# A change to a kernel

A Trainium2 kernel in Tile for eight cores. Each change is traced through the code before it is run; then its result is given, and at the end why.

## The inputs

From the reference program:

~~~python
D_MODEL = 1024
BATCH = 1
SEQ = 2048
DEPTH = 1
EPS = 1e-6
CONV_WIDTH = 4
MIX_WIDTH = 2 * D_MODEL
ATT_HEAD_DIM = 64
ATT_WIDTH = MIX_WIDTH // 4
ATT_HEADS = ATT_WIDTH // ATT_HEAD_DIM
Q_BLOCK = 128
SSD_HEAD_DIM = 64
SSD_WIDTH = MIX_WIDTH // 2
SSD_HEADS = SSD_WIDTH // SSD_HEAD_DIM
SSD_GROUPS = 2
SSD_STATE = 128
SSD_CHUNK = 128
SSD_CONV_DIM = SSD_WIDTH + 2 * SSD_GROUPS * SSD_STATE
DT_MIN = 0.001
DT_MAX = 0.1
LRU_WIDTH = MIX_WIDTH // 4
LRU_BLOCKS = 8
LRU_BLOCK_DIM = LRU_WIDTH // LRU_BLOCKS
LRU_C = 8.0
IN_SIZES = (ATT_WIDTH, ATT_WIDTH, ATT_WIDTH, ATT_WIDTH, ATT_HEADS,
            SSD_WIDTH, SSD_CONV_DIM, SSD_HEADS,
            LRU_WIDTH, LRU_WIDTH)
D_IN = sum(IN_SIZES)
kernel_name = 'hymba_fox_ssd_rglru_hybrid'
~~~

The reference program's inputs, by name, type and shape, before any split over the cores:

~~~text
x: bfloat16 [1, 2048, 1024]
norm_g: bfloat16 [1, 1024]
w_in: bfloat16 [1, 1024, 5656]
q_norm_g: bfloat16 [1, 64]
k_norm_g: bfloat16 [1, 64]
forget_b: bfloat16 [1, 8]
ssd_conv_w: bfloat16 [1, 4, 1536]
ssd_conv_b: bfloat16 [1, 1536]
ssd_dt_bias: bfloat16 [1, 16]
ssd_a_log: bfloat16 [1, 16]
ssd_d: bfloat16 [1, 16]
ssd_norm_g: bfloat16 [1, 1024]
lru_conv_w: bfloat16 [1, 4, 512]
lru_conv_b: bfloat16 [1, 512]
lru_w_a: bfloat16 [1, 8, 64, 64]
lru_b_a: bfloat16 [1, 512]
lru_w_x: bfloat16 [1, 8, 64, 64]
lru_b_x: bfloat16 [1, 512]
lru_lambda: bfloat16 [1, 512]
w_out: bfloat16 [1, 2048, 1024]
~~~

## The kernel

This version passes the check below.

~~~python
import math
import concourse.bass as bass
from concourse import mybir
from concourse.libnrt import PhysicalAddress, get_dma_mask_from_physical, logical_to_physical_core_id
AF = mybir.ActivationFunctionType
ALU = mybir.AluOpType
AX = mybir.AxisListType
BF = mybir.dt.bfloat16
F32 = mybir.dt.float32
GROUPS = [list(range(8))]
NEG = -30000.0
C_Q, C_K, C_V, C_ZA, C_F = 0, 512, 1024, 1536, 2048
C_ZS, C_XS, C_BC, C_DT, C_XL, C_ZL = 2056, 3080, 4104, 4616, 4632, 5144
def input_shard_spec():
    s = ("core_a", "core_b", "hbm")
    return {
        "forget_b": (None, s),
        "ssd_dt_bias": (None, s),
        "ssd_a_log": (None, s),
        "ssd_d": (None, s),
        "lru_conv_w": (None, None, s),
        "lru_conv_b": (None, s),
        "lru_w_a": (None, s, None, None),
        "lru_b_a": (None, s),
        "lru_w_x": (None, s, None, None),
        "lru_b_x": (None, s),
        "lru_lambda": (None, s),
    }
def kernel(tc, ins, outs):
    nc = tc.nc
    out = outs[0][0]
    from contextlib import ExitStack
    with ExitStack() as es:
        sb = es.enter_context(tc.sbuf_pool(name="sb", bufs=1))
        wk = es.enter_context(tc.sbuf_pool(name="wk", bufs=2))
        psG = es.enter_context(tc.psum_pool(name="psG", bufs=4))
        psS = es.enter_context(tc.psum_pool(name="psS", bufs=3))
        psV = es.enter_context(tc.psum_pool(name="psV", bufs=1))
        def gps(dt=F32):
            return psG.tile([128, 512 if dt == F32 else 1024], dt, name="g")
        def bcast(ap, shape):
            return ap.to_broadcast(shape)
        nosync = mybir.DependencyInfo(mybir.DependencyClass.NoSync, mybir.DependencyReason.DATA)
        sync = mybir.DependencyInfo(mybir.DependencyClass.Sync, mybir.DependencyReason.DATA)
        phase = {"gate": None, "ops": []}
        def act(out, in_, func, **kw):
            i = nc.scalar.activation(out=out, in_=in_, func=func, **kw)
            if func in (AF.Exp, AF.Ln, AF.Silu, AF.Tanh):
                if phase["gate"] is not None:
                    tc.add_manual_dep(i.ins, phase["gate"].ins.name, nosync, reason="table phase")
                phase["ops"].append(i)
            return i
        def table_gate(func):
            g = nc.scalar.preload_act_table_set(func)
            for o in phase["ops"]:
                tc.add_manual_dep(g.ins, o.ins.name, nosync, reason="table phase")
            phase["gate"], phase["ops"] = g, []
        table_gate("natural_log_exp_and_others")
        pid = nc.sync.partition_id()
        x_sb = sb.tile([128, 2, 1024], BF, name="x_sb")
        for t in range(2):
            for ph in range(2):
                nc.sync.dma_start(
                    out=x_sb[ph * 64:(ph + 1) * 64, t, :],
                    in_=ins["x"][0][bass.ds(pid * 64 + (t * 2 + ph) * 512, 64), :],
                )
        g_bc = sb.tile([128, 1024], BF, name="g_bc", tag="g_bc")
        nc.scalar.dma_start(out=g_bc[:], in_=ins["norm_g"][0:1, :].to_broadcast([128, 1024]))
        w_in = ins["w_in"][0].rearrange("(k p) c -> p k c", p=128)
        vlast = [None]
        def load_w(name, segs, width, after=None):
            w = sb.tile([128, 8, width], BF, name=name, tag=name)
            o = 0
            for base, n in segs:
                d = nc.sync.dma_start(out=w[:, :, o:o + n], in_=w_in[:, :, bass.ds(pid * n + base, n)])
                if after is not None:
                    tc.add_manual_dep(d.ins, after.ins.name, sync, reason="load order")
                o += n
            return w
        dma = nc.sync.dma_start
        def col(ap):
            return ap[:, :].rearrange("o c -> c o")
        cwT = ins["ssd_conv_w"][0].rearrange("k c -> c k")
        cbT = ins["ssd_conv_b"][:, :].rearrange("o c -> c o")
        small = lambda n, w, dt=BF: sb.tile([128, w], dt, name=n)
        W0 = load_w("W0", [(C_Q, 64), (C_K, 64)], 128)
        qkg = small("qkg", 1)
        dma(out=qkg[0:64, :], in_=col(ins["q_norm_g"]))
        dma(out=qkg[64:128, :], in_=col(ins["k_norm_g"]))
        WV = load_w("WV", [(C_V, 64), (C_F, 1), (C_DT, 2)], 67)
        b3 = small("b3", 3)
        dma(out=b3[:, 0:1], in_=ins["forget_b"][:, :].to_broadcast([128, 1]))
        dma(out=b3[:, 1:3], in_=ins["ssd_dt_bias"][:, :].to_broadcast([128, 2]))
        al = small("al", 2)
        dma(out=al[:], in_=ins["ssd_a_log"][:, :].to_broadcast([128, 2]))
        lam = small("lam", 1)
        dma(out=lam[64:128, :], in_=col(ins["lru_lambda"]))
        W2 = load_w("W2", [(C_BC, 64), (C_XL, 64)], 128)
        cw2 = small("cw2", 5)
        dma(out=cw2[0:64, 0:4], in_=cwT[bass.ds(pid * 64 + 1024, 64), :])
        dma(out=cw2[0:64, 4:5], in_=cbT[bass.ds(pid * 64 + 1024, 64), :])
        dma(out=cw2[64:128, 0:4], in_=ins["lru_conv_w"][0].rearrange("k c -> c k"))
        dma(out=cw2[64:128, 4:5], in_=col(ins["lru_conv_b"]))
        Wg = small("Wg", 128)
        dma(out=Wg[64:128, 0:64], in_=ins["lru_w_x"][0, 0])
        dma(out=Wg[64:128, 64:128], in_=ins["lru_w_a"][0, 0])
        bg = small("bg", 1)
        dma(out=bg[0:64, :], in_=col(ins["lru_b_x"]))
        dma(out=bg[64:128, :], in_=col(ins["lru_b_a"]))
        W1 = load_w("W1", [(C_XS, 128)], 128)
        cw1 = small("cw1", 5)
        dma(out=cw1[:, 0:4], in_=cwT[bass.ds(pid * 128, 128), :])
        dma(out=cw1[:, 4:5], in_=cbT[bass.ds(pid * 128, 128), :])
        dsk = small("dsk", 1)
        for h in range(2):
            dma(out=dsk[h * 64:(h + 1) * 64, :], in_=ins["ssd_d"][:, h:h + 1].to_broadcast([64, 1]))
        ng = small("ng", 8)
        dma(out=ng[:], in_=ins["ssd_norm_g"][0].rearrange("(r p) -> p r", p=128))
        def tri(name, keep, fill, base_val, mult, step, op):
            t = sb.tile([128, 128], BF, name=name)
            nc.gpsimd.memset(t[:], keep)
            nc.gpsimd.affine_select(out=t[:], in_=t[:], compare_op=op, fill=fill, base=base_val,
                                    pattern=[[step, 128]], channel_multiplier=mult)
            return t
        ident = tri("ident", 1.0, 0.0, 0, 1, -1, ALU.is_equal)
        qa = sb.tile([128, 2048], BF, name="qa")
        ka = sb.tile([128, 2048], BF, name="ka")
        vo = sb.tile([128, 16, 128], BF, name="vo")
        raw2 = sb.tile([128, 4 + 2048], BF, name="raw2", tag="raw2")
        raw1 = sb.tile([128, 4 + 2048], BF, name="raw1", tag="raw1")
        cpad = sb.tile([128, 16, 70], BF, name="cpad")
        wpad = [sb.tile([128, 4, 70], BF, name=f"wpad{i}") for i in range(2)]
        ones = sb.tile([128, 128], BF, name="ones")
        on512 = sb.tile([128, 128], BF, name="on512")
        blk = sb.tile([128, 128], BF, name="blk")
        onesf = sb.tile([128, 16], F32, name="onesf")
        fp = sb.tile([128, 2, 16], F32, name="fp")
        vm = nc.vector.memset
        vm(blk[:], 0.0)
        vm(blk[0:64, 0:64], 1.0 / 64)
        vm(blk[64:128, 64:128], 1.0 / 64)
        ONE2 = 1.0019378662109375
        vm(ones[:].bitcast(F32), ONE2)
        vm(on512[:], 0.25 / 512)
        vm(qa[64:69, :].bitcast(F32), ONE2)
        vm(cpad[:].rearrange("p c j -> p (c j)").bitcast(F32), ONE2)
        for i in range(2):
            vm(wpad[i][:].rearrange("p c j -> p (c j)").bitcast(F32), ONE2)
        vm(vo[:].bitcast(F32)[:, :, 32:64], ONE2)
        vm(raw2[:, 0:4], 0.0)
        vm(raw1[:, 0:4], 0.0)
        vm(Wg[0:64, :], 0.0)
        vm(onesf[:], 1.0)
        vm(fp[:, 1, 0:1], 0.0)
        ss = sb.tile([128, 2], F32, name="ss")
        rs = sb.tile([128, 2], F32, name="rs")
        xps = []
        for t in range(2):
            junk = wk.tile([128, 1024], BF, name="junk", tag="w2a")
            nc.scalar.activation(out=junk[:], in_=x_sb[:, t, :], func=AF.Square, accum_out=ss[:, t:t + 1])
            act(rs[:, t:t + 1], ss[:, t:t + 1], AF.Ln, scale=1.0 / 1024, bias=1e-6)
            act(rs[:, t:t + 1], rs[:, t:t + 1], AF.Exp, scale=-0.5)
            u = wk.tile([128, 1024], BF, name="u", tag="w2b")
            pt = gps(BF)
            for hh in range(2):
                sl = slice(hh * 512, (hh + 1) * 512)
                st = nc.vector.scalar_tensor_tensor(out=u[:, sl], in0=x_sb[:, t, sl], scalar=rs[:, t:t + 1],
                                               in1=g_bc[:, sl], op0=ALU.mult, op1=ALU.mult)
                if t == 1 and hh == 0:
                    tc.add_manual_dep(st.ins, xcopy.ins.name, nosync, reason="first piece first")
                for k in range(hh * 4, hh * 4 + 4):
                    nc.tensor.transpose(out=pt[:, k * 128:(k + 1) * 128], in_=u[:, k * 128:(k + 1) * 128],
                                        identity=ident[:])
            for ph in range(2):
                xp = sb.tile([128, 8, 64], BF, name=f"xp{t}{ph}", tag=f"xp{t}{ph}")
                src = pt[:].rearrange("p (k a i) -> p k a i", k=8, a=2)[:, :, ph, :]
                if ph == 0:
                    xcopy = nc.vector.tensor_copy(out=xp[:], in_=src)
                else:
                    nc.scalar.copy(out=xp[:], in_=src)
                xps.append(xp)
        uu = [sb.tile([128, 8, 8, 64], BF, name=f"uT{p}", tag="U", bufs=4) for p in range(4)]
        with tc.collective(replica_groups=GROUPS, shared_outs=[t[:] for t in uu], sems=4) as cc:
            incs = [cc.remote_dma_broadcast_einops(uu[p][:], xps[p][:], remote_sem=cc.sems[p],
                                                   repeat="R p k i -> S p k R i") for p in range(4)]
            for p in range(4):
                cc.wait_inc(cc.sems[p], incs[p], acquire=[uu[p][:]])
        uT = [t[:].rearrange("p k r i -> p k (r i)") for t in uu]
        R = slice(64, 128)
        tri_le = tri("tri_le", 1.0, 0.0, 0, -1, 1, ALU.is_ge)
        tri_gt = tri("tri_gt", 1.0, 0.0, 0, 1, -1, ALU.is_gt)
        maskS = tri("maskS", 0.0, NEG, 0, 1, -1, ALU.is_ge)
        maskT = tri("maskT", 0.0, NEG, 0, -1, 1, ALU.is_ge)
        qkgs = sb.tile([128, 1], F32, name="qkgs")
        pts = nc.gpsimd.tensor_scalar
        def pmul(o, i, c):
            pts(out=o, in0=i, scalar1=c, scalar2=1.0, op0=ALU.mult, op1=ALU.mult)
        pmul(qkgs[0:64, :], qkg[0:64, :], 0.125)
        pmul(qkgs[64:128, :], qkg[64:128, :], 1.0)
        cf2 = sb.tile([128, 5], F32, name="cf2")
        cf1 = sb.tile([128, 5], F32, name="cf1")
        nc.gpsimd.tensor_copy(out=cf2[:], in_=cw2[:])
        nc.gpsimd.tensor_copy(out=cf1[:], in_=cw1[:])
        cd2 = sb.tile([128, 4, 128], BF, name="cd2")
        sp4 = sb.tile([128, 2], F32, name="sp4")
        t_ab = sb.tile([128, 4], F32, name="t_ab")
        bgh = sb.tile([128, 1], F32, name="bgh")
        aexp = sb.tile([128, 2], F32, name="aexp")
        diagD = sb.tile([128, 128], BF, name="diagD")
        ngf = sb.tile([128, 8], F32, name="ngf")
        dskf = sb.tile([128, 1], F32, name="dskf")
        def late_params():
            act(t_ab[R, 0:1], lam[R, :], AF.Abs)
            act(t_ab[R, 1:2], t_ab[R, 0:1], AF.Exp, scale=-1.0)
            act(t_ab[R, 2:3], t_ab[R, 1:2], AF.Ln, bias=1.0)
            act(aexp[:], al[:], AF.Exp)
            pts(out=t_ab[R, 3:4], in0=lam[R, :], scalar1=-1.0, scalar2=0.0, op0=ALU.mult, op1=ALU.max)
            nc.gpsimd.tensor_tensor(out=t_ab[R, 3:4], in0=t_ab[R, 3:4], in1=t_ab[R, 2:3], op=ALU.add)
            pmul(sp4[R, 0:1], t_ab[R, 3:4], 4.0)
            pmul(sp4[R, 1:2], t_ab[R, 3:4], -4.0)
            pmul(aexp[:], aexp[:], -1.0)
        def later_params():
            for cd, cf in ((cd2, cf2),):
                for j in range(4):
                    pts(out=cd[:, j, :], in0=ident[:], scalar1=cf[:, j:j + 1], scalar2=1.0, op0=ALU.mult, op1=ALU.mult)
            pmul(bgh[:], bg[:], 0.5)
            pmul(dskf[:], dsk[:], 1.0)
            pmul(ngf[:], ng[:], 0.5)
            pts(out=diagD[:], in0=ident[:], scalar1=dskf[:], scalar2=1.0, op0=ALU.mult, op1=ALU.mult)
        post = [sb.tile([128, 1024], BF, name=f"post{h}") for h in range(2)]
        xsS = sb.tile([128, 2048], BF, name="xsS")
        szA = sb.tile([128, 2048], BF, name="szA")
        szS = sb.tile([128, 2048], BF, name="szS")
        z3 = sb.tile([128, 16, 3], F32, name="z3")
        def proj(W, b):
            ps = gps()
            for k in range(8):
                nc.tensor.matmul(ps[:], lhsT=W[:, k, :], rhs=uT[b][:, k, :], start=(k == 0), stop=(k == 7))
            return ps
        def rawproj(W, raw, b):
            ps = proj(W, b)
            nc.scalar.copy(out=raw[:, 4 + b * 512:4 + (b + 1) * 512], in_=ps[:])
        def xs_conv(b):
            ps = proj(W1, b)
            c0 = 4 + b * 512
            nc.scalar.copy(out=raw1[:, c0:c0 + 512], in_=ps[:])
            acc = wk.tile([128, 512], F32, name="acc", tag="w2a")
            nc.scalar.activation(out=acc[:], in_=ps[:], func=AF.Identity, scale=cf1[:, 3:4], bias=cf1[:, 4:5])
            for j in (1, 2, 3):
                nc.vector.scalar_tensor_tensor(out=(xsS[:, b * 512:(b + 1) * 512] if j == 3 else acc[:]),
                                               in0=raw1[:, c0 - j:c0 - j + 512], scalar=cf1[:, 3 - j:4 - j],
                                               in1=acc[:], op0=ALU.mult, op1=ALU.add)
        def conv(raw, cd, b):
            ps = gps()
            c0 = 4 + b * 512
            for j in range(4):
                nc.tensor.matmul(ps[:], lhsT=cd[:, 3 - j, :], rhs=raw[:, c0 - j:c0 - j + 512], start=(j == 0),
                                 stop=(j == 3))
            return ps
        qk_t = {}
        def qk_proj(b):
            ps = proj(W0, b)
            bs = slice(b * 512, (b + 1) * 512)
            sq = wk.tile([128, 512], BF, name="sq", tag="w1b")
            nc.scalar.activation(out=sq[:], in_=ps[:], func=AF.Square)
            qk_t[b] = ps, sq
        def qk_norm(b):
            ps, sq = qk_t[b]
            bs = slice(b * 512, (b + 1) * 512)
            p2 = gps()
            nc.tensor.matmul(p2[:], lhsT=blk[:], rhs=sq[:], start=True, stop=True)
            rq = wk.tile([128, 512], F32, name="rq", tag="w2b")
            act(rq[:], p2[:], AF.Ln, bias=1e-6)
            act(rq[:], rq[:], AF.Exp, scale=-0.5)
            nc.vector.scalar_tensor_tensor(out=qa[0:64, bs], in0=ps[0:64, :], scalar=qkgs[0:64, :], in1=rq[0:64, :],
                                           op0=ALU.mult, op1=ALU.mult)
            nc.vector.scalar_tensor_tensor(out=ka[0:64, bs], in0=ps[R, :], scalar=qkgs[R, :], in1=rq[R, :],
                                           op0=ALU.mult, op1=ALU.mult)
        def v_proj(b):
            ps = gps()
            pv = ps[:, 0:268].rearrange("p (t c) -> p t c", t=4)
            for t in range(4):
                for k in range(8):
                    nc.tensor.matmul(pv[:, t, :], lhsT=uT[b][:, k, t * 128:(t + 1) * 128], rhs=WV[:, k, :],
                                     start=(k == 0), stop=(k == 7))
            vlast[0] = nc.scalar.copy(out=vo[:, b * 4:(b + 1) * 4, 0:64], in_=pv[:, :, 0:64])
            nc.vector.tensor_tensor(out=z3[:, b * 4:(b + 1) * 4, :], in0=pv[:, :, 64:67],
                                    in1=b3[:].unsqueeze(1).to_broadcast([128, 4, 3]), op=ALU.add)
        for b in range(4):
            qk_proj(b)
            v_proj(b)
            qk_norm(b)
            if b == 1:
                late_params()
                rawproj(W2, raw2, 0)
                xs_conv(0)
                W4 = load_w("W4", [(C_ZA, 64), (C_ZL, 64)], 128, after=vlast[0])
                W3 = load_w("W3", [(C_ZS, 128)], 128)
        rawproj(W2, raw2, 1)
        xs_conv(1)
        nc.vector.tensor_scalar(out=z3[:, :, 0:1], in0=z3[:, :, 0:1], scalar1=-1.0, scalar2=None, op0=ALU.mult)
        e3 = sb.tile([128, 16, 3], F32, name="e3")
        act(e3[:], z3[:], AF.Abs)
        act(e3[:], e3[:], AF.Exp, scale=-1.0)
        act(e3[:], e3[:], AF.Ln, bias=1.0)
        sp3 = sb.tile([128, 16, 3], F32, name="sp3")
        nc.vector.scalar_tensor_tensor(out=sp3[:], in0=z3[:], scalar=0.0, in1=e3[:], op0=ALU.max, op1=ALU.add)
        adt = sb.tile([128, 16, 2], BF, name="adt")
        nc.vector.tensor_tensor(out=adt[:], in0=sp3[:, :, 1:3], in1=aexp[:].unsqueeze(1).to_broadcast([128, 16, 2]),
                                op=ALU.mult)
        adf = adt[:].rearrange("p c h -> p (c h)")
        adx = sb.tile([128, 16, 2, 64], BF, name="adx")
        nc.gpsimd.tensor_copy(out=adx[:], in_=adt[:].unsqueeze(3).to_broadcast([128, 16, 2, 64]))
        segs = []
        for b in range(4):
            seg = sb.tile([128, 4, 2, 128], BF, name="seg", tag="seg", bufs=2)
            nc.gpsimd.tensor_tensor(out=seg[:].rearrange("p c h s -> p (c h) s"),
                                    in0=tri_gt[:].unsqueeze(1).to_broadcast([128, 8, 128]),
                                    in1=adf[:, b * 8:(b + 1) * 8].unsqueeze(2).to_broadcast([128, 8, 128]),
                                    op=ALU.mult)
            segs.append(seg)
        def split(dst_hi, dst_lo, src, tmp):
            nc.vector.tensor_copy(out=dst_hi, in_=src)
            nc.vector.tensor_tensor(out=tmp, in0=src, in1=dst_hi, op=ALU.subtract)
            nc.vector.tensor_copy(out=dst_lo, in_=tmp)
        nc.vector.tensor_copy(out=fp[:, 0, :], in_=sp3[:, :, 0])
        nc.vector.tensor_tensor_scan(out=fp[:, 1, 1:16], data0=onesf[:, 0:15], data1=fp[:, 0, 0:15], initial=0.0,
                                     op0=ALU.mult, op1=ALU.add)
        fh = sb.tile([128, 2, 16], BF, name="fh")
        fl = sb.tile([128, 2, 16], BF, name="fl")
        ft = sb.tile([128, 2, 16], F32, name="ft")
        split(fh[:], fl[:], fp[:], ft[:])
        pc = gps()
        nc.tensor.matmul(pc[:, 0:16], lhsT=tri_le[:], rhs=fh[:, 0, :], start=True, stop=False)
        nc.tensor.matmul(pc[:, 0:16], lhsT=tri_le[:], rhs=fl[:, 0, :], start=False, stop=False)
        nc.tensor.matmul(pc[:, 0:16], lhsT=ones[:], rhs=fh[:, 1, :], start=False, stop=False)
        nc.tensor.matmul(pc[:, 0:16], lhsT=ones[:], rhs=fl[:, 1, :], start=False, stop=True)
        c1 = sb.tile([128, 16], F32, name="c1")
        c2 = sb.tile([128, 16], F32, name="c2")
        nc.vector.tensor_copy(out=c1[:], in_=pc[:, 0:16])
        nc.vector.tensor_copy(out=cpad[:, :, 66], in_=c1[:])
        nc.vector.tensor_tensor(out=c2[:], in0=c1[:], in1=cpad[:, :, 66], op=ALU.subtract)
        nc.vector.tensor_copy(out=cpad[:, :, 67], in_=c2[:])
        nc.vector.tensor_tensor(out=c1[:], in0=c2[:], in1=cpad[:, :, 67], op=ALU.subtract)
        nc.vector.tensor_copy(out=cpad[:, :, 68], in_=c1[:])
        for b in range(4):
            pr = gps()
            for t in range(4):
                nc.tensor.matmul(pr[0:69, t * 128:(t + 1) * 128], lhsT=cpad[:, b * 4 + t, 0:69], rhs=ident[:],
                                 start=True, stop=True)
            nc.scalar.copy(out=ka[64:69, b * 512:(b + 1) * 512], in_=pr[64:69, :])
        pd = gps()
        nc.tensor.matmul(pd[:, 0:32], lhsT=tri_gt[:], rhs=adf, start=True, stop=True)
        nc.tensor.matmul(pd[:, 32:64], lhsT=ones[:], rhs=adf, start=True, stop=True)
        dec = sb.tile([128, 2, 16, 2], F32, name="dec")
        act(dec[:].rearrange("p a c h -> p (a c h)"), pd[:, 0:64], AF.Exp)
        dtd = sb.tile([128, 16, 2], F32, name="dtd")
        nc.vector.tensor_tensor(out=dtd[:], in0=sp3[:, :, 1:3], in1=dec[:, 0], op=ALU.mult)
        mxs = {}
        def att_max(b, ts):
            if b not in mxs:
                mxs[b] = wk.tile([128, 4, 4], F32, name="mx"), wk.tile([128, 4], F32, name="nw")
                if b < 3:
                    nc.vector.memset(mxs[b][0][:], -3.0e38)
            mx, nw = mxs[b]
            for t in ts:
                q0 = (b * 4 + t) * 128
                for j in range(b + 1):
                    w = 512 if j < b else (t + 1) * 128
                    ps = psS.tile([128, 512], F32, name="s")
                    nc.tensor.matmul(ps[:, 0:w], lhsT=qa[0:69, q0:q0 + 128], rhs=ka[0:69, j * 512:j * 512 + w],
                                     start=True, stop=(j < b), skip_group_check=True)
                    if j == b:
                        nc.tensor.matmul(ps[:, w - 128:w], lhsT=ident[:], rhs=maskS[:], start=False, stop=True,
                                         skip_group_check=True)
                    nc.vector.tensor_reduce(out=mx[:, t, j:j + 1], in_=ps[:, 0:w], axis=AX.X, op=ALU.max)
            if ts[-1] != 3:
                return
            nc.vector.tensor_reduce(out=nw[:], in_=mx[:], axis=AX.X, op=ALU.max, negate=True)
            wp = wpad[b % 2]
            nc.vector.tensor_scalar(out=nw[:], in0=nw[:], scalar1=2.0, scalar2=None, op0=ALU.add)
            nc.vector.tensor_copy(out=wp[:, :, 64], in_=nw[:])
            nc.vector.tensor_tensor(out=wp[:, :, 65], in0=nw[:], in1=wp[:, :, 64], op=ALU.subtract)
            pw = gps()
            for t in range(4):
                nc.tensor.matmul(pw[0:69, t * 128:(t + 1) * 128], lhsT=wp[:, t, 0:69], rhs=ident[:], start=True, stop=True)
            nc.scalar.copy(out=qa[64:66, b * 512:(b + 1) * 512], in_=pw[64:66, :])
        E = sb.tile([128, 2048], BF, name="E")
        sE = sb.tile([128, 16, 2, 128], BF, name="sE", tag="sE")
        def decay(b):
            pe = gps()
            for c in range(4):
                nc.tensor.matmul(pe[:, c * 128:(c + 1) * 128],
                                 lhsT=adx[:, b * 4 + c].rearrange("p h e -> p (h e)"),
                                 rhs=tri_le[:], start=True, stop=True)
            act(E[:, b * 512:(b + 1) * 512], pe[:], AF.Exp)
            for i in range(2):
                pg = gps()
                for j in range(4):
                    nc.tensor.matmul(pg[:, j * 128:(j + 1) * 128], lhsT=segs[b][:, i * 2 + j // 2, j % 2, :], rhs=tri_le[:],
                                     start=True, stop=True)
                cc0 = b * 4 + i * 2
                act(sE[:, cc0:cc0 + 2].rearrange("p c h s -> p (c h s)"), pg[:], AF.Exp)
        rawproj(W2, raw2, 2)
        xs_conv(2)
        decay(0)
        att_max(0, (0, 1, 2, 3))
        rawproj(W2, raw2, 3)
        xs_conv(3)
        decay(1)
        att_max(1, (0, 1, 2, 3))
        decay(2)
        att_max(2, (0, 1, 2, 3))
        decay(3)
        later_params()
        table_gate("silu_and_others")
        tr = [sb.tile([128, 1024], F32, name=f"tr{h}") for h in range(2)]
        th = [sb.tile([128, 1024], F32, name=f"th{h}") for h in range(2)]
        ixc = [sb.tile([128, 1024], BF, name=f"ixc{h}") for h in range(2)]
        pgrp = nc.sync.snap(pid // 4)
        BC = sb.tile([128, 2, 2048], BF, name="BC", tag="BC")
        BT, CT = BC[:, 0, :], BC[:, 1, :]
        def bc_proj(b):
            h, a = divmod(b, 2)
            cs = slice(a * 512, (a + 1) * 512)
            bs = slice(b * 512, (b + 1) * 512)
            ps = conv(raw2, cd2, b)
            act(post[h][0:64, cs], ps[0:64, :], AF.Silu, bias=cf2[0:64, 4:5])
            nc.scalar.activation(out=post[h][R, cs], in_=ps[R, :], func=AF.Identity, bias=cf2[R, 4:5])
        bc_last = [None]
        def bc_exchange():
            e = sb.tile([128, 8, 1024], BF, name="ev", tag="ev")
            with tc.collective(replica_groups=GROUPS, shared_outs=[e[:]], sems=4) as cc:
                for b in range(4):
                    h, a = divmod(b, 2)
                    bc_proj(b)
                    cs = slice(a * 512, (a + 1) * 512)
                    dst = e[h * 64:(h + 1) * 64, :, cs]
                    inc = cc.remote_dma_broadcast_einops(dst, post[h][0:64, cs], remote_sem=cc.sems[b],
                                                         repeat="R p f -> S p R f")
                    cc.wait_inc(cc.sems[b], inc, acquire=[dst])
            for h in range(2):
                hs = slice(h * 1024, (h + 1) * 1024)
                eh = e[h * 64:(h + 1) * 64]
                for j in range(2):
                    js = slice(j * 64, (j + 1) * 64)
                    nc.sync.dma_start(out=BT[js, hs], in_=eh[:, bass.ds(pgrp * 2 + j, 1), :])
                    bc_last[0] = nc.sync.dma_start(out=CT[js, hs], in_=eh[:, bass.ds(pgrp * 2 + 4 + j, 1), :])
        def lru_gates(b):
            h, a = divmod(b, 2)
            cs = slice(a * 512, (a + 1) * 512)
            gp = psV.tile([128, 512], F32, name="pv")
            nc.tensor.matmul(gp[:], lhsT=Wg[:], rhs=post[h][:, cs], start=True, stop=True)
            ti = wk.tile([128, 512], BF, name="ti", tag="w1b")
            act(ti[R, :], gp[0:64, :], AF.Tanh, scale=0.5, bias=bgh[0:64, :])
            act(tr[h][R, cs], gp[R, :], AF.Tanh, scale=0.5, bias=bgh[R, :])
            act(th[h][R, cs], tr[h][R, cs], AF.Tanh, scale=sp4[R, 0:1], bias=sp4[R, 0:1])
            nc.vector.scalar_tensor_tensor(out=ixc[h][R, cs], in0=ti[R, :], scalar=1.0, in1=post[h][R, cs],
                                           op0=ALU.add, op1=ALU.mult)
        def xs_silu(b):
            bs = slice(b * 512, (b + 1) * 512)
            act(xsS[:, bs], xsS[:, bs], AF.Silu)
        def z_proj(W, dst, b):
            ps = proj(W, b)
            t = wk.tile([128, 512], BF, name="zt", tag="w1a")
            act(t[:], ps[:], AF.Tanh, scale=0.5)
            nc.vector.scalar_tensor_tensor(out=dst[:, b * 512:(b + 1) * 512], in0=t[:], scalar=1.0, in1=ps[:],
                                           op0=ALU.add, op1=ALU.mult)
        Sall = sb.tile([128, 17, 128], BF, name="Sall", tag="raw1")
        nc.gpsimd.memset(Sall[:, 0, :], 0.0)
        xpad = [sb.tile([128, 4, 2, 128], BF, name=f"xpad{i}") for i in range(2)]
        for i in range(2):
            nc.gpsimd.memset(xpad[i][:], 0.0)
        mixS = [sb.tile([128, 8, 2, 64], BF, name=f"mixS{h}", tag=f"xp0{h}") for h in range(2)]
        mixA = [sb.tile([128, 8, 2, 64], BF, name=f"mixA{h}", tag=f"xp1{h}") for h in range(2)]
        recvS = [sb.tile([128, 8, 128], BF, name=f"recvS{h}", tag=("W2", "W1")[h]) for h in range(2)]
        recvA = [sb.tile([128, 8, 128], BF, name=f"recvA{h}", tag=("W4", "W3")[h]) for h in range(2)]
        ssd_t = {}
        def ssd_a(b):
            c4 = slice(b * 4, (b + 1) * 4)
            pcb = psS.tile([128, 512], F32, name="s")
            for c in range(4):
                cc_ = slice((b * 4 + c) * 128, (b * 4 + c + 1) * 128)
                nc.tensor.matmul(pcb[:, c * 128:(c + 1) * 128], lhsT=BT[:, cc_], rhs=CT[:, cc_], start=True, stop=True)
            CB = wk.tile([128, 4, 128], BF, name="CB", tag="w1b")
            nc.vector.tensor_tensor(out=CB[:], in0=pcb[:].rearrange("p (c l) -> p c l", c=4),
                                    in1=tri_le[:].unsqueeze(1).to_broadcast([128, 4, 128]), op=ALU.mult)
            M = wk.tile([128, 4, 2, 128], BF, name="M")
            for hh in range(2):
                nc.vector.tensor_tensor(out=M[:, :, hh, :], in0=sE[:, c4, hh, :], in1=CB[:], op=ALU.mult)
            ptx = psS.tile([128, 1024], BF, name="s")
            for c in range(4):
                cc_ = slice((b * 4 + c) * 128, (b * 4 + c + 1) * 128)
                nc.tensor.transpose(out=ptx[:, c * 128:(c + 1) * 128], in_=xsS[:, cc_], identity=ident[:])
                nc.tensor.transpose(out=ptx[:, 512 + c * 128:512 + (c + 1) * 128], in_=BT[:, cc_], identity=ident[:])
            Bt = wk.tile([128, 4, 128], BF, name="Bt")
            nc.scalar.copy(out=Bt[:].rearrange("p c n -> p (c n)"), in_=ptx[:, 512:1024])
            px = ptx[:, 0:512].rearrange("p (c h e) -> p c h e", c=4, h=2)
            xp_ = xpad[b % 2]
            for hh in range(2):
                nc.vector.tensor_tensor(out=xp_[:, :, hh, hh * 64:(hh + 1) * 64], in0=px[:, :, hh, :],
                                        in1=sp3[:, c4, 1 + hh].unsqueeze(2).to_broadcast([128, 4, 64]), op=ALU.mult)
            xd = wk.tile([128, 4, 2, 64], BF, name="xd")
            nc.vector.tensor_tensor(out=xd[:], in0=px, in1=dtd[:, c4, :].unsqueeze(3).to_broadcast([128, 4, 2, 64]),
                                    op=ALU.mult)
            ssd_t[b] = (M, Bt, xp_, xd)
        def ssd_b(b):
            h, a = divmod(b, 2)
            bs = slice(b * 512, (b + 1) * 512)
            M, Bt, xp_, xd = ssd_t[b]
            pst = gps()
            for c in range(4):
                nc.tensor.matmul(pst[:, c * 128:(c + 1) * 128], lhsT=Bt[:, c, :],
                                 rhs=xd[:, c].rearrange("p h e -> p (h e)"), start=True, stop=True)
            for c in range(4):
                cg = b * 4 + c
                for hh in range(2):
                    e = slice(hh * 64, (hh + 1) * 64)
                    nc.vector.scalar_tensor_tensor(out=Sall[:, cg + 1, e], in0=Sall[:, cg, e],
                                                   scalar=dec[:, 1, cg, hh:hh + 1],
                                                   in1=pst[:, c * 128 + hh * 64:c * 128 + (hh + 1) * 64],
                                                   op0=ALU.mult, op1=ALU.add)
            po = gps()
            for c in range(4):
                cg = b * 4 + c
                nc.tensor.matmul(po[:, c * 128:(c + 1) * 128], lhsT=Sall[:, cg, :], rhs=CT[:, cg * 128:(cg + 1) * 128],
                                 start=True, stop=True)
            t1 = wk.tile([128, 512], F32, name="t1")
            nc.vector.tensor_tensor(out=t1[:], in0=po[:], in1=E[:, bs], op=ALU.mult)
            py = gps()
            for c in range(4):
                cg = b * 4 + c
                o = py[:, c * 128:(c + 1) * 128]
                nc.tensor.matmul(o, lhsT=diagD[:], rhs=xsS[:, cg * 128:(cg + 1) * 128], start=True, stop=False)
                for hh in range(2):
                    nc.tensor.matmul(o, lhsT=xp_[:, c, hh, :], rhs=M[:, c, hh, :], start=False, stop=(hh == 1))
            t2 = wk.tile([128, 512], BF, name="t2")
            nc.vector.tensor_tensor(out=t2[:], in0=py[:], in1=t1[:], op=ALU.add)
            nc.vector.tensor_tensor(out=mixS[h][:, :, a, :], in0=t2[:].rearrange("p (s i) -> p s i", s=8),
                                    in1=szS[:, bs].rearrange("p (s i) -> p s i", s=8), op=ALU.mult)
        lprev = sb.tile([128, 1], F32, name="lprev")
        def lru_a(h):
            av, m2 = tr[h], th[h]
            act(av[R, :], tr[h][R, :], AF.Exp, scale=sp4[R, 1:2], bias=sp4[R, 1:2])
            a2 = sb.tile([128, 1024], F32, name="a2", tag="raw2")
            nc.gpsimd.tensor_tensor(out=a2[R, :], in0=av[R, :], in1=av[R, :], op=ALU.mult)
            nc.vector.scalar_tensor_tensor(out=m2[R, :], in0=a2[R, :], scalar=1.0, in1=m2[R, :],
                                           op0=ALU.add, op1=ALU.mult)
        def lru_b(h):
            m2 = th[h]
            act(m2[R, :], m2[R, :], AF.Ln, bias=1e-18)
            act(m2[R, :], m2[R, :], AF.Exp, scale=0.5, bias=-math.log(4.0))
            if h == 0:
                nc.vector.memset(m2[R, 0:1], 0.25)
            nc.vector.tensor_tensor(out=m2[R, :], in0=m2[R, :], in1=ixc[h][R, :], op=ALU.mult)
        def lru_c(h):
            hs = slice(h * 1024, (h + 1) * 1024)
            hv = sb.tile([128, 1024], F32, name="hv", tag="raw2")
            nc.vector.tensor_tensor_scan(out=hv[R, :], data0=tr[h][R, :], data1=th[h][R, :],
                                         initial=(0.0 if h == 0 else lprev[R, :]), op0=ALU.mult, op1=ALU.add)
            if h == 0:
                nc.vector.tensor_copy(out=lprev[R, :], in_=hv[R, 1023:1024])
            nc.vector.tensor_tensor(out=mixA[h][R].rearrange("p s a i -> p a s i"),
                                    in0=hv[R, :].rearrange("p (a s i) -> p a s i", a=2, s=8),
                                    in1=szA[R, hs].rearrange("p (a s i) -> p a s i", a=2, s=8), op=ALU.mult)
        att_t = {}
        def att(b, k0=0, k1=None, pool=None):
            if k0 == 0:
                att_t[b] = psV.tile([128, 512], F32, name="pv") if pool is None else gps()
            pv = att_t[b]
            n = 4 * b + 4
            for kt in range(k0, n if k1 is None else k1):
                q0 = max(0, kt - 4 * b) * 128
                ps = psS.tile([128, 512], F32, name="s")
                diag = kt >= 4 * b
                nc.tensor.matmul(ps[:, q0:512], lhsT=ka[0:69, kt * 128:(kt + 1) * 128],
                                 rhs=qa[0:69, b * 512 + q0:(b + 1) * 512], start=True, stop=not diag,
                                 skip_group_check=True)
                if diag:
                    nc.tensor.matmul(ps[:, q0:q0 + 128], lhsT=ident[:], rhs=maskT[:], start=False, stop=True,
                                     skip_group_check=True)
                P = wk.tile([128, 512], BF, name="P", bufs=3)
                act(P[:, q0:512], ps[:, q0:512], AF.Exp)
                nc.tensor.matmul(pv[:, q0:512], lhsT=vo[:, kt, :], rhs=P[:, q0:512], start=(kt == 0),
                                 stop=(kt == n - 1), skip_group_check=True)
        def att_out(b, keep):
            pv = att_t[b]
            bs = slice(b * 512, (b + 1) * 512)
            rl = wk.tile([128, 512], F32, name="rl")
            if keep:
                nc.scalar.copy(out=rl[0:64, :], in_=pv[64:128, :])
            else:
                act(rl[0:64, :], pv[64:128, :], AF.Ln)
            pz = wk.tile([64, 512], F32, name="pz", tag="w2a")
            nc.vector.tensor_tensor(out=pz[:], in0=pv[0:64, :], in1=szA[0:64, bs], op=ALU.mult)
            att_t[b] = rl, pz, keep
        def att_fin(b):
            h, a = divmod(b, 2)
            rl, pz, keep = att_t[b]
            if keep:
                act(rl[0:64, :], rl[0:64, :], AF.Ln)
            act(rl[0:64, :], rl[0:64, :], AF.Exp, scale=-1.0, bias=-math.log(2.0))
            nc.vector.tensor_tensor(out=mixA[h][0:64, :, a, :], in0=pz[:].rearrange("p (s i) -> p s i", s=8),
                                    in1=rl[0:64, :].rearrange("p (s i) -> p s i", s=8), op=ALU.mult)
        def a2a(dst, src):
            with tc.collective(replica_groups=GROUPS, shared_outs=[dst[:]], sems=1) as cc:
                (recv,) = cc.sems
                inc = cc.remote_dma_broadcast_einops(dst[:], src[:].rearrange("p s a i -> p s (a i)"),
                                                     remote_sem=recv, rearrange="R p S f -> S p R f")
                cc.wait_inc(recv, inc, acquire=[dst[:]])
        wo = []
        w_out = ins["w_out"][0]
        def wdma(**kw):
            d = nc.sync.dma_start(**kw)
            tc.add_manual_dep(d.ins, bc_last[0].ins.name, nosync, reason="after the exchange")
        def load_wo():
            for i in range(4):
                w = sb.tile([128, 4, 1024], BF, name=f"wo{i}", tag="U", bufs=4)
                if i < 2:
                    wdma(out=w[:], in_=w_out[512 + i * 512:1024 + i * 512].rearrange("(r p) d -> p r d", p=128))
                else:
                    j = i - 2
                    wdma(out=w[0:64], in_=w_out[j * 256:(j + 1) * 256].rearrange("(r p) d -> p r d", p=64))
                    wdma(out=w[64:128],
                                        in_=w_out[1536 + j * 256:1536 + (j + 1) * 256].rearrange("(r p) d -> p r d", p=64))
                wo.append(w)
        xn = [sb.tile([128, 8, 128], BF, name=f"xn{h}", tag=("W0", "xn1")[h]) for h in range(2)]
        def ssd_norm(h):
            sq = wk.tile([128, 8, 128], BF, name="sq2", tag="M")
            nc.vector.tensor_tensor(out=sq[:], in0=recvS[h][:], in1=recvS[h][:], op=ALU.mult)
            pn = gps()
            for g in range(2):
                for r in range(4):
                    nc.tensor.matmul(pn[:, g * 128:(g + 1) * 128], lhsT=on512[:], rhs=sq[:, g * 4 + r, :],
                                     start=(r == 0), stop=(r == 3))
            rn = wk.tile([128, 2, 128], F32, name="rn", tag="t1")
            rb = wk.tile([128, 2, 128], BF, name="rb")
            act(rn[:].rearrange("p g f -> p (g f)"), pn[:, 0:256], AF.Ln, bias=1e-6)
            act(rb[:], rn[:], AF.Exp, scale=-0.5)
            for r in range(8):
                nc.vector.scalar_tensor_tensor(out=xn[h][:, r, :], in0=recvS[h][:, r, :], scalar=ngf[:, r:r + 1],
                                               in1=rb[:, r // 4], op0=ALU.mult, op1=ALU.mult)
        def gather(cc, sem, dst):
            for arm in tc.SwitchCoreId([mybir.EngineType.Pool]):
                r = arm.logical % 8
                phys = [logical_to_physical_core_id(arm.logical - r + i, arm.node_id_4) for i in range(8)]
                masks = [get_dma_mask_from_physical(p, phys[0]) for p in phys]
                if r:
                    d = PhysicalAddress.from_phys(phys[0], node_id=arm.node_id_4)
                    cc.remote_dma(dst[:, r, :], dst[:, 0, :], remote_sem=sem, pid=d.pnc, routing_id=d.rid,
                                  dma_engine_mask=masks[r])
                else:
                    cc.wait_entry_barrier(synchronizes=[dst[:, 1:8, :]])
                    cc.wait_inc(sem, sum(m.bit_count() for m in masks[1:]), acquire=[dst[:, 1:8, :]])
        def a2a_in(cc, sem, dst, src):
            inc = cc.remote_dma_broadcast_einops(dst[:], src[:].rearrange("p s a i -> p s (a i)"),
                                                 remote_sem=sem, rearrange="R p S f -> S p R f")
            cc.wait_inc(sem, inc, acquire=[dst[:]])
        out4 = out.rearrange("(h a r i) d -> h a i r d", h=2, a=2, r=8)
        PIECES = {1: [(0, 512), (512, 512)], 0: [(0, 512), (512, 256), (768, 256)]}
        def outproj(h):
            for n, (c0, w) in enumerate(PIECES[h]):
                ns = slice(c0, c0 + w)
                po = gps()
                for r in range(8):
                    nc.tensor.matmul(po[:, 0:w], lhsT=xn[h][:, r, :], rhs=wo[r // 4][:, r % 4, ns], start=(r == 0),
                                     stop=False)
                for r in range(8):
                    nc.tensor.matmul(po[:, 0:w], lhsT=recvA[h][:, r, :], rhs=wo[2 + r // 4][:, r % 4, ns], start=False,
                                     stop=(r == 7))
                nc.vector.tensor_tensor(out=ogs[h][n][:, 0, :], in0=po[:, 0:w], in1=x_sb[:, h, ns], op=ALU.add)
        def send(cc, h):
            for n, (c0, w) in enumerate(PIECES[h]):
                ns = slice(c0, c0 + w)
                og = ogs[h][n]
                gather(cc, cc.sems[2 + (1 - h) * 2 + n], og)
                with tc.If(pid == 0):
                    for a in range(2):
                        nc.sync.dma_start(out=out4[h, a, :, :, ns], in_=og[a * 64:(a + 1) * 64])
        bc_exchange()
        for b in range(4):
            xs_silu(b)
        att_max(3, (0, 1, 2, 3))
        table_gate("exp_and_others")
        z_proj(W4, szA, 3)
        z_proj(W3, szS, 0)
        ssd_a(0)
        att(3, 0, 4)
        z_proj(W3, szS, 1)
        ssd_a(1)
        ssd_b(0)
        lru_gates(0)
        lru_gates(1)
        lru_a(0)
        att(3, 4, 8)
        z_proj(W4, szA, 2)
        ssd_a(2)
        ssd_b(1)
        a2a(recvS[0], mixS[0])
        att(3, 8, 12)
        z_proj(W3, szS, 2)
        lru_gates(2)
        lru_gates(3)
        lru_a(1)
        att(3, 12, 16)
        att_out(3, True)
        z_proj(W3, szS, 3)
        ssd_a(3)
        ssd_b(2)
        att(2, 0, 4)
        z_proj(W4, szA, 0)
        ssd_b(3)
        a2a(recvS[1], mixS[1])
        att(2, 4, 8)
        z_proj(W4, szA, 1)
        load_wo()
        att(2, 8, 12)
        att_out(2, True)
        table_gate("natural_log_exp_and_others")
        for h in range(2):
            lru_b(h)
            lru_c(h)
        og01 = sb.tile([128, 2, 8, 512], BF, name="og01", tag="ev")
        og2 = sb.tile([128, 8, 512], BF, name="og2", tag="sE")
        og3 = sb.tile([128, 2, 8, 256], BF, name="og3", tag="BC")
        ogs = {1: [og01[:, 0], og01[:, 1]], 0: [og2[:], og3[:, 0], og3[:, 1]]}
        with tc.collective(replica_groups=GROUPS, shared_outs=[recvA[0][:], recvA[1][:]] +
                           [g[:, 1:8, :] for h in (1, 0) for g in ogs[h]], sems=7) as cc:
            att_fin(3)
            att_fin(2)
            a2a_in(cc, cc.sems[0], recvA[1], mixA[1])
            att(1)
            att_out(1, False)
            att_fin(1)
            ssd_norm(1)
            ssd_norm(0)
            outproj(1)
            att(0, pool=1)
            att_out(0, False)
            att_fin(0)
            a2a_in(cc, cc.sems[1], recvA[0], mixA[0])
            send(cc, 1)
            outproj(0)
            send(cc, 0)
~~~

## The check

Each version is built for the chip and then run in the instruction-level simulator with its race detector on. The run must end, and the outputs must be finite and agree with the reference within bounds. A version can fail by a data race, a semaphore race, a deadlock, NaN or inf, wrong values, a read of memory that it has not written, or a refusal by the build. The simulator fills memory that was never written with NaN and refuses most reads of bytes that still belong to an earlier tile. Tile gives a tile its slot at its first write; tiles of one tag take their slots in the order in which the code first writes them, while other ready work may be reordered; a deadlock over slots is found when the kernel is built. The race detector takes semaphore waits and drains, with what follows from them, as order. Queue order serves between TensorE's matmuls and transposes, except in the row-tile case below; on another engine it does not order a compute instruction's write after an earlier compute instruction's read, whatever the distance. It also counts as data races, when nothing orders them, two engines on one PSUM bank and 32-partition quadrant, reads included; two matmuls from different row tiles of one tiling mode into one bank and quadrant; and two Pool instructions in which different Q7 cores both read or both write the same 16 partitions, the cores being counted from each operand's start partition. A wait on an engine's compute instruction covers its earlier compute instructions. Most reads of SBUF or PSUM bytes last written under another tensor's name are refused, padding included.

## Change 1, to the kernel above

~~~diff
--- before.py
+++ after.py
@@ -291,11 +291,12 @@
             v_proj(b)
             qk_norm(b)
             if b == 1:
+                W4 = load_w("W4", [(C_ZA, 64), (C_ZL, 64)], 128, after=vlast[0])
+                W3 = load_w("W3", [(C_ZS, 128)], 128)
+            if b == 2:
                 late_params()
                 rawproj(W2, raw2, 0)
-                xs_conv(0)
-                W4 = load_w("W4", [(C_ZA, 64), (C_ZL, 64)], 128, after=vlast[0])
-                W3 = load_w("W3", [(C_ZS, 128)], 128)
+        xs_conv(0)
         rawproj(W2, raw2, 1)
         xs_conv(1)
         nc.vector.tensor_scalar(out=z3[:, :, 0:1], in0=z3[:, :, 0:1], scalar1=-1.0, scalar2=None, op0=ALU.mult)
@@ -330,7 +331,7 @@
         fl = sb.tile([128, 2, 16], BF, name="fl")
         ft = sb.tile([128, 2, 16], F32, name="ft")
         split(fh[:], fl[:], fp[:], ft[:])
-        pc = gps()
+        pc = psS.tile([128, 512], F32, name="s")
         nc.tensor.matmul(pc[:, 0:16], lhsT=tri_le[:], rhs=fh[:, 0, :], start=True, stop=False)
         nc.tensor.matmul(pc[:, 0:16], lhsT=tri_le[:], rhs=fl[:, 0, :], start=False, stop=False)
         nc.tensor.matmul(pc[:, 0:16], lhsT=ones[:], rhs=fh[:, 1, :], start=False, stop=False)
@@ -344,12 +345,12 @@
         nc.vector.tensor_tensor(out=c1[:], in0=c2[:], in1=cpad[:, :, 67], op=ALU.subtract)
         nc.vector.tensor_copy(out=cpad[:, :, 68], in_=c1[:])
         for b in range(4):
-            pr = gps()
+            pr = psS.tile([128, 512], F32, name="s")
             for t in range(4):
                 nc.tensor.matmul(pr[0:69, t * 128:(t + 1) * 128], lhsT=cpad[:, b * 4 + t, 0:69], rhs=ident[:],
                                  start=True, stop=True)
             nc.scalar.copy(out=ka[64:69, b * 512:(b + 1) * 512], in_=pr[64:69, :])
-        pd = gps()
+        pd = psS.tile([128, 512], F32, name="s")
         nc.tensor.matmul(pd[:, 0:32], lhsT=tri_gt[:], rhs=adf, start=True, stop=True)
         nc.tensor.matmul(pd[:, 32:64], lhsT=ones[:], rhs=adf, start=True, stop=True)
         dec = sb.tile([128, 2, 16, 2], F32, name="dec")
@@ -401,17 +402,21 @@
                                      start=True, stop=True)
                 cc0 = b * 4 + i * 2
                 act(sE[:, cc0:cc0 + 2].rearrange("p c h s -> p (c h s)"), pg[:], AF.Exp)
-        rawproj(W2, raw2, 2)
-        xs_conv(2)
         decay(0)
         att_max(0, (0, 1, 2, 3))
+        rawproj(W2, raw2, 2)
+        att_max(1, (0, 1))
+        decay(1)
+        att_max(1, (2, 3))
+        xs_conv(2)
+        att_max(2, (0,))
+        decay(2)
+        att_max(2, (1,))
         rawproj(W2, raw2, 3)
+        decay(3)
+        att_max(2, (2,))
         xs_conv(3)
-        decay(1)
-        att_max(1, (0, 1, 2, 3))
-        decay(2)
-        att_max(2, (0, 1, 2, 3))
-        decay(3)
+        att_max(2, (3,))
         later_params()
         table_gate("silu_and_others")
         tr = [sb.tile([128, 1024], F32, name=f"tr{h}") for h in range(2)]
@@ -434,6 +439,8 @@
                 for b in range(4):
                     h, a = divmod(b, 2)
                     bc_proj(b)
+                    if b:
+                        att_max(3, (b - 1,))
                     cs = slice(a * 512, (a + 1) * 512)
                     dst = e[h * 64:(h + 1) * 64, :, cs]
                     inc = cc.remote_dma_broadcast_einops(dst, post[h][0:64, cs], remote_sem=cc.sems[b],
@@ -449,7 +456,7 @@
         def lru_gates(b):
             h, a = divmod(b, 2)
             cs = slice(a * 512, (a + 1) * 512)
-            gp = psV.tile([128, 512], F32, name="pv")
+            gp = gps()
             nc.tensor.matmul(gp[:], lhsT=Wg[:], rhs=post[h][:, cs], start=True, stop=True)
             ti = wk.tile([128, 512], BF, name="ti", tag="w1b")
             act(ti[R, :], gp[0:64, :], AF.Tanh, scale=0.5, bias=bgh[0:64, :])
@@ -680,60 +687,59 @@
         bc_exchange()
         for b in range(4):
             xs_silu(b)
-        att_max(3, (0, 1, 2, 3))
+        att_max(3, (3,))
         table_gate("exp_and_others")
+        z_proj(W3, szS, 0)
         z_proj(W4, szA, 3)
-        z_proj(W3, szS, 0)
+        lru_gates(0)
         ssd_a(0)
         att(3, 0, 4)
         z_proj(W3, szS, 1)
+        lru_gates(1)
         ssd_a(1)
         ssd_b(0)
-        lru_gates(0)
-        lru_gates(1)
         lru_a(0)
         att(3, 4, 8)
-        z_proj(W4, szA, 2)
+        z_proj(W3, szS, 2)
+        lru_gates(2)
         ssd_a(2)
         ssd_b(1)
         a2a(recvS[0], mixS[0])
+        lru_gates(3)
+        z_proj(W4, szA, 2)
+        lru_a(1)
         att(3, 8, 12)
-        z_proj(W3, szS, 2)
-        lru_gates(2)
-        lru_gates(3)
-        lru_a(1)
-        att(3, 12, 16)
-        att_out(3, True)
         z_proj(W3, szS, 3)
+        z_proj(W4, szA, 0)
         ssd_a(3)
         ssd_b(2)
-        att(2, 0, 4)
-        z_proj(W4, szA, 0)
+        z_proj(W4, szA, 1)
+        att(3, 12, 16)
+        load_wo()
+        table_gate("natural_log_exp_and_others")
         ssd_b(3)
         a2a(recvS[1], mixS[1])
-        att(2, 4, 8)
-        z_proj(W4, szA, 1)
-        load_wo()
-        att(2, 8, 12)
-        att_out(2, True)
-        table_gate("natural_log_exp_and_others")
-        for h in range(2):
-            lru_b(h)
-            lru_c(h)
+        lru_b(0)
+        att_out(3, False)
+        lru_b(1)
+        lru_c(0)
+        att_fin(3)
+        lru_c(1)
         og01 = sb.tile([128, 2, 8, 512], BF, name="og01", tag="ev")
         og2 = sb.tile([128, 8, 512], BF, name="og2", tag="sE")
         og3 = sb.tile([128, 2, 8, 256], BF, name="og3", tag="BC")
         ogs = {1: [og01[:, 0], og01[:, 1]], 0: [og2[:], og3[:, 0], og3[:, 1]]}
         with tc.collective(replica_groups=GROUPS, shared_outs=[recvA[0][:], recvA[1][:]] +
                            [g[:, 1:8, :] for h in (1, 0) for g in ogs[h]], sems=7) as cc:
-            att_fin(3)
+            att(2, pool=1)
+            att_out(2, False)
             att_fin(2)
             a2a_in(cc, cc.sems[0], recvA[1], mixA[1])
+            ssd_norm(1)
+            ssd_norm(0)
             att(1)
             att_out(1, False)
             att_fin(1)
-            ssd_norm(1)
-            ssd_norm(0)
             outproj(1)
             att(0, pool=1)
             att_out(0, False)
~~~

### Trace

1. The hunks, in order.
   - Loop hunk: the loads of `W4` and `W3` stay at `b == 1`; `late_params()` and `rawproj(W2, raw2, 0)` move to `b == 2`; `xs_conv(0)` moves behind the loop. Touches `raw1`, `raw2`, psG, tag `w2a`.
   - `pc`, four `pr` and `pd` move from psG to psS, tag `s`, 3 slots.
   - `decay`, `att_max`, `rawproj` and `xs_conv` are interleaved anew; `att_max(1)` and `att_max(2)` are split.
   - `att_max(3, (b - 1,))` enters `bc_exchange`; only `(3,)` is left after it.
   - `gp` of `lru_gates` moves from psV to psG.
   - The tail is reordered: `z_proj`, `lru_gates`, `ssd_a/b`, `att`, `load_wo`, the last table gate, `lru_b/c`. `att_out(3)` and `att_out(2)` now use `keep=False`; `att(2, pool=1)` enters the last collective; `ssd_norm` goes before `att(1)`.

2. Loop hunk. Who writes `aexp` before `adt` reads it? `late_params` at `b == 2`, still before the `adt` line. `after=vlast[0]` at `b == 1` names the copy of `v_proj(1)`, already issued, so it is not None. `xs_conv(0)` reads `raw1` columns from 4-3=1, zeroed by `vm(raw1[:, 0:4], 0.0)`. `xs_conv` still runs 0, 1, 2, 3; each reads 3 columns of the one before. `raw2` is filled by `rawproj` 0, 1, 2, 3, all ahead of `bc_proj`. The Pool instructions of `late_params` keep their neighbours: the `cf2`/`cf1` copies before, the `adx` copy after.

3. psS hunk. Shape [128, 512] F32 is 2048 bytes, one bank, the size of the `s` slots. Order of first writes: pc, pr0..pr3, pd, then `att_max` tiles. With 3 slots pr2 takes the slot of pc once `c1` has been copied out. Does the copy of `c1` wait on any later `s` tile? It needs only four matmuls on `fh` and `fl`. pr0 needs `cpad`, which comes from `c1`, hence from pc alone. No cycle. Each tile's copy-out reads only columns and partitions its own matmuls wrote (0:16, rows 64:69, 0:64).

4. Accumulation in pc. The four matmuls share columns 0:16, first `start=True`. The Trainium skill's PSUM page says the first matmul of a group clears the bits of its bank and the others add; no other group is open in that bank, since a live tile owns it. Holds.

5. Split `att_max`. Trips for `b = 2`: ts=(0,) makes `mx`, `nw`, memsets `mx` to -3.0e38 and writes `mx[:, 0, 0:3]`; (1,) and (2,) find `b in mxs`; (3,) passes `ts[-1] != 3` and finishes. For `b = 1`, (0,1) returns early since ts[-1]=1, and (2,3) finishes. For `b = 3` no memset is made, but j runs 0..3 for every t, so all 16 cells are written before the reduce. Tag `mx` has 2 slots: mx2 reuses mx0's, mx3 reuses mx1's, whose last reads lie before. The same holds for `nw`. `wpad[1]`, used by b=1, is free by the last trip of b=3.

6. Could an early part of `att_max(b)` read changed `qa`? It reads rows 0:69 of its own 128 columns. Rows 64:66 of that block are overwritten only by the final copy of the same b, and Tile's tracking orders that write behind the earlier TensorE reads. The +2.0 correction for the ones rows still fits. Parts (0), (1), (2) of b=3 precede the copy.

7. `decay` and `seg`. `seg` has 2 slots; seg2 on Pool waits for `decay(0)`, seg3 for `decay(1)`. Does `decay(0)` or `decay(1)` need Pool work queued behind seg2? `adx` and `tri_le` are earlier; `later_params` is not used by `decay`. The order 0, 1, 2, 3 is kept. No circle.

8. `att_max` within `bc_exchange`. It adds TensorE writes into psS and VectorE reduces; no semaphore of `cc` and no `shared_outs` byte is touched. There is no gated ACT function, so the silu phase is undisturbed. The final `qa` copy is `nc.scalar.copy`, outside the gating.

9. `gp` in psG. `Wg`, `post`, `bgh` are unchanged, and 512 F32 columns are one bank. Its readers are three ACT instructions, `ti` and `tr` from PSUM and `th` from SBUF; none waits on a later psG tile. Tag `w1b` now sees ti0, CB0, ti1, CB1, ti2, CB2, ti3, CB3 with 2 slots. CB1 needs CB0 freed by the M products of `ssd_a(0)`, and ti1 needs ti0 freed by the `ixc` line. Both are earlier. psV then holds only att(3) and att(1), and att(1) follows `att_out(3, False)`.

10. Table phases. Between the exp gate and the log gate: all `z_proj` (W3 0,1,2,3; W4 3,2,0,1), `lru_gates` 0..3, `lru_a` 0 and 1, all of att(3). Does any Tanh come after the last gate? `ssd_b(3)`, the exchange and `lru_b/c` hold none; Exp and Ln remain. The Trainium skill's ScalarE page says `natural_log_exp_and_others` holds both, so att(2) and `att_out(3, False)` fit.

11. Data order in the tail. `lru_a(0)` follows gates 0 and 1, `lru_a(1)` follows 2 and 3. szS: 0 before `ssd_b(0)`, 1 before `ssd_b(1)`, 2 before `ssd_b(2)`, 3 before `ssd_b(3)`. szA: all four before `att_out(3)` and `lru_c`. The `M` slots: M2 needs `ssd_b(0)`, M3 needs `ssd_b(1)`, the two `sq2` need `ssd_b(2)` and `ssd_b(3)`; each is earlier in the text. `lprev` is written by `lru_c(0)` before `lru_c(1)` reads it.

12. Tag reuse. `load_wo` takes the four `U` slots: the last reads of `uT` are in `z_proj(W4, szA, 1)`, printed before it. `raw2`: a2(0), a2(1), hv(0), hv(1), each last read before the next first write. `recvA` takes W4/W3 after the last `z_proj`; og2 takes sE after `ssd_a(3)`, og3 takes BC after `ssd_b(3)`.

13. `rl` and `pz` (`w2a`) have 2 slots. rl3 is written in `att_out(3, False)` and released by `att_fin(3)`; then rl2, released by `att_fin(2)`; rl1 and rl0 follow. At most one lives at a time. Under `keep=False` Ln is in `att_out` and skipped in `att_fin`, so the value is the same.

14. att(2) in psG: kt=0 writes all 512 columns with `start=True`, and kt=8..11 narrow to q0=0,128,256,384. psG has three other slots, and nothing else is started before `att_out(2)` frees the bank. ACT reads partitions 64:128 and VectorE 0:64, different quadrants. `a2a_in` of `mixA[1]` follows `att_fin(3)`, `lru_c(1)` and `att_fin(2)`, so every part is written.

15. Weighing. No step leaves an open fault. The riskiest new access is att(3)'s long hold on the only psV slot, with `lru_gates` and att(2) now in the shared psG; it closes with `gp = gps()` and with `att_out(3, False)` ahead of att(1). The next is `load_wo` over `U`, closed by the last `z_proj` before it. The forecast is that the version passes.

Verdict before the run: it passes the check (chance of passing: 88 in 100).

### Result

The version passed the check.

## Why change 1 passed

A near version deadlocked:

~~~text
concourse.bass_interp.DeadlockException: Deadlock detected!
Tile pv_1117 (needed by I-1118, InstMatmult from kernel.py::460) is waiting for a slot of tag 'pv' (without tag= or offset=, a tile's tag is its name) of pool 'psV' (bufs=1); all of that tag's slots are held by pv_1084.
Tile s_1370 (needed by I-1371, InstMatmult from kernel.py::501) is waiting for a slot of tag 's' (without tag= or offset=, a tile's tag is its name) of pool 'psS' (bufs=3); all of that tag's slots are held by s_1124, s_1228, s_1360.
If the tiles on a line above must be live at the same time, raise bufs= for their tag or give some of them another tag.
[cut]
~~~

From that version to this one:

~~~diff
--- before.py
+++ after.py
@@ -457,5 +457,5 @@
             h, a = divmod(b, 2)
             cs = slice(a * 512, (a + 1) * 512)
-            gp = psV.tile([128, 512], F32, name="pv")
+            gp = gps()
             nc.tensor.matmul(gp[:], lhsT=Wg[:], rhs=post[h][:, cs], start=True, stop=True)
             ti = wk.tile([128, 512], BF, name="ti", tag="w1b")
~~~

The place most likely to break is the single psV slot. `att(3, 0, 4)` fills its `pv` tile and only `att_out(3, False)` frees it; the new order puts `lru_gates(1)`, `(2)` and `(3)` between. `gp = gps()` keeps them off that slot.

The near version has `gp = psV.tile(...)`. pv_1117, needed by the `gp` matmul, waits for pv_1084, likely att(3)'s tile. The rest is likely, since the message names no roles. Without gp(1), `ti` is not written. `CB` shares tag `w1b`, and by the check's rule first writes follow code order, so CB(1), CB(2) and CB(3) wait too. Their `pcb` tiles, likely s_1124, s_1228 and s_1360, then hold all three `s` slots. s_1370 is likely the `ptx` of `ssd_a(3)`. `att(3, 12, 16)`, behind it, cannot get a score tile, so `att_out(3, False)` never frees psV.

The earlier kernel also had psV gates inside att(3), yet passed: only `ssd_a(2)` stood between its first gate and `att_out(3, True)`, so one `pcb` could stick and two `s` slots remained. The build finds this deadlock; nothing reaches a chip.

The trace in hindsight. The forecast was right. Step 9 decides it: it puts `gp` in psG, lists the alternation of `ti` and `CB` on `w1b`, and step 15 names att(3)'s long hold on psV, closed by `gp = gps()`. Neither step followed the block on to the three `s` slots.

Step 9, false: "Its readers are three ACT instructions". `gp` has two ACT readers, `ti` and `tr`; `th` reads `tr[h]`.

The result settles the doubts over slots in steps 3, 7, 9, 12, 13 and 14. No step rested on left-out lines.

To carry over. When a reordering puts a PSUM request between a long accumulation's first tile and its release, check that the request uses another pool; else follow the blocked tile through shared tags and count the slots its waiters hold.
